# A change to a kernel

A Trainium2 kernel in Tile for eight cores. Each change is traced through the code before it is run; then its result is given, and at the end why.

## The inputs

From the reference program:

~~~python
D_MODEL = 1024
BATCH = 1
SEQ = 2048
DEPTH = 1
N_MEM = 256
GRID_W = 64
HEAD_DIM = 128
D_MIX = 2 * D_MODEL
A_WIDTH = D_MIX // 2
A_HEADS = A_WIDTH // HEAD_DIM
A_KV_HEADS = A_HEADS // 4
A_GROUP = A_HEADS // A_KV_HEADS
A_KV_WIDTH = A_KV_HEADS * HEAD_DIM
Q_BLOCK = 128
ROPE_AXIS_DIM = HEAD_DIM // 2
ROPE_THETA = 10000.0
B_WIDTH = D_MIX // 4
B_HEADS = B_WIDTH // HEAD_DIM
B_QKV_WIDTH = 3 * B_WIDTH
N_DIR = 2
CONV_K = 5
CHUNK = 64
M_WIDTH = D_MIX // 4
M_HEADS = M_WIDTH // HEAD_DIM
IN_WIDTHS = (A_WIDTH, A_KV_WIDTH, A_KV_WIDTH, B_QKV_WIDTH, N_DIR * B_HEADS, N_DIR * B_HEADS, M_WIDTH, D_MIX)
IN_WIDTH = A_WIDTH + 2 * A_KV_WIDTH + B_QKV_WIDTH + 2 * N_DIR * B_HEADS + M_WIDTH + D_MIX
EPS = 1e-6
kernel_name = "hybrid_parallel_axialgqa_gdeltanet_memxattn"
_drawn_inputs = setup_float32
def setup_float32(seed: int = 0) -> dict:
    key = jax.random.key(0)
    ks = jax.random.split(key, 16)
    f32 = jnp.float32
    nrm = lambda k, shp: jax.random.normal(k, shp, f32)
    dt = jnp.exp(jax.random.uniform(ks[8], (DEPTH, N_DIR, B_HEADS), f32, np.log(1e-3), np.log(1e-1)))
    return {
        "x": nrm(ks[0], (BATCH, SEQ, D_MODEL)),
        "mem": nrm(ks[1], (BATCH, N_MEM, D_MODEL)),
        "norm_pre_w": 1.0 + 0.02 * nrm(ks[2], (DEPTH, D_MODEL)),
        "w_in": nrm(ks[3], (DEPTH, D_MODEL, IN_WIDTH)) * D_MODEL ** -0.5,
        "q_norm_w": 1.0 + 0.02 * nrm(ks[4], (DEPTH, HEAD_DIM)),
        "k_norm_w": 1.0 + 0.02 * nrm(ks[5], (DEPTH, HEAD_DIM)),
        "conv_w": nrm(ks[6], (DEPTH, CONV_K, B_QKV_WIDTH)) * CONV_K ** -0.5,
        "a_log": jnp.log(jax.random.uniform(ks[7], (DEPTH, N_DIR, B_HEADS), f32, 1.0, 16.0)),
        "dt_bias": dt + jnp.log(-jnp.expm1(-dt)),
        "delta_norm_w": 1.0 + 0.02 * nrm(ks[9], (DEPTH, HEAD_DIM)),
        "mem_norm_w": 1.0 + 0.02 * nrm(ks[10], (DEPTH, D_MODEL)),
        "w_mem_kv": nrm(ks[11], (DEPTH, D_MODEL, 2 * M_WIDTH)) * D_MODEL ** -0.5,
        "w_out": nrm(ks[12], (DEPTH, D_MIX, D_MODEL)) * D_MIX ** -0.5,
        "norm_post_w": 1.0 + 0.02 * nrm(ks[13], (DEPTH, D_MODEL)),
    }
def setup_float32(seed=0):
    import zlib
    import numpy as np
    out = dict(_drawn_inputs(seed))
    spreads = {}
    factors = {'q_norm_w': 8.0,
     'k_norm_w': 8.0,
     'delta_norm_w': 3.708,
     'mem_norm_w': 8.0,
     'norm_post_w': 3.878}
    for name, (base, spread) in spreads.items():
        noise = np.random.default_rng([zlib.crc32(name.encode()), seed]).standard_normal(out[name].shape)
        drawn = base * np.exp(spread * noise) if base else spread * noise
        out[name] = __import__('jax').numpy.asarray(drawn.astype(out[name].dtype))
    for name, factor in factors.items():
        out[name] = (out[name] * factor).astype(out[name].dtype)
    return out
def setup_inputs():
    return {k: jnp.asarray(v).astype(jnp.bfloat16) for k, v in setup_float32(0).items()}
~~~

## The kernel

This version passes the check below.

~~~python
import math
import ml_dtypes
import numpy as np
import concourse.bass as bass
from concourse import mybir
BF = mybir.dt.bfloat16
F32 = mybir.dt.float32
U16 = mybir.dt.uint16
ACT = mybir.ActivationFunctionType
ALU = mybir.AluOpType
AX = mybir.AxisListType
PSUM = bass.MemoryType.PSUM
GROUP = [list(range(8))]
S = 2048
D = 1024
TOK = 256
NT = 16
EPS = 1e-6
ALL = ("core_a", "core_b", "hbm")
C_MNEG, C_ID, C_BD, C_M5, C_M5T, C_M6T, C_INC = (128 * i for i in range(7))
C_IST = 896
C_MST = 928
C_ROT = 1088
C_SEL = 1216
C_D = 1232
C_W = 1234
def input_shard_spec():
    return {
        "x": (None, ALL, None),
        "w_mem_kv": (None, None, ALL),
        "a_log": (None, "hbm", ("core_a", "core_b")),
        "dt_bias": (None, "hbm", ("core_a", "core_b")),
    }
def _dir_table():
    tab = np.zeros((2, 128, C_W), np.float32)
    r = np.arange(128)
    for d in range(2):
        t = tab[d]
        row, col = r[:, None], r[None, :]
        before = (row < col) if d == 0 else (row > col)
        upto = before | (row == col)
        t[:, C_MNEG : C_MNEG + 128] = np.where(upto, 0.0, -30000.0)
        t[:, C_ID : C_ID + 128] = np.eye(128)
        t[:, C_BD : C_BD + 128] = (row // 32) == (col // 32)
        after = (row > col) if d == 0 else (row < col)
        def lev(l):
            return after & ((row >> l) != (col >> l)) & ((row >> (l + 1)) == (col >> (l + 1)))
        t[:, C_M5 : C_M5 + 128] = lev(5)
        t[:, C_M5T : C_M5T + 128] = lev(5).T
        t[:, C_M6T : C_M6T + 128] = lev(6).T
        t[:, C_INC : C_INC + 128] = upto
        for p in range(128):
            t[p, C_IST + p % 32] = 1.0
        for l in range(5):
            m = lev(l)[:32, :32]
            t[:, C_MST + 32 * l : C_MST + 32 * (l + 1)] = np.tile(m, (4, 1))
        for i in range(128):
            q = (i % 64) // 32
            if q == 0:
                t[i + 32, C_ROT + i] = -1.0
            else:
                t[i - 32, C_ROT + i] = 1.0
        for p in range(64):
            t[p, C_SEL + p // 4] = 1.0
        t[:, C_D] = d
        t[:, C_D + 1] = 1 - d
    return tab.reshape(256, C_W).astype(ml_dtypes.bfloat16)
def _rope_table():
    inv = 10000.0 ** (-np.arange(0, 64, 2, dtype=np.float64) / 64)
    tok = np.arange(S)
    ang = np.zeros((128, S))
    for d in range(128):
        pos = tok // 64 if d < 64 else tok % 64
        ang[d] = pos * inv[d % 32]
    out = np.zeros((8, 128, 2, TOK), np.float32)
    for c in range(8):
        a = ang[:, c * TOK : (c + 1) * TOK]
        out[c, :, 0] = np.cos(a)
        out[c, :, 1] = np.sin(a)
    return out.reshape(1024, 2 * TOK)
def kernel(tc, ins, outs):
    nc = tc.nc
    out = outs[0]
    pe, ve, sc, gp, sy = nc.tensor, nc.vector, nc.scalar, nc.gpsimd, nc.sync
    lowp = nc.allow_low_precision(reason="bf16 operands, fp32 accumulation")
    lowp.__enter__()
    x, mem, w_in = ins["x"], ins["mem"], ins["w_in"]
    dirt = nc.inline_tensor(_dir_table(), name="dirtab")
    ropet = nc.inline_tensor(_rope_table(), name="ropetab")
    pid_s = sy.partition_id()
    dir_a = sc.partition_id() % 2
    import contextlib
    es = contextlib.ExitStack()
    P = es.enter_context(tc.tile_pool(name="main", bufs=1))
    W = es.enter_context(tc.tile_pool(name="wts", bufs=5))
    T2 = es.enter_context(tc.tile_pool(name="tmp2", bufs=2))
    T1 = es.enter_context(tc.tile_pool(name="tmp1", bufs=1))
    T3 = es.enter_context(tc.tile_pool(name="tmp3", bufs=3))
    PS = es.enter_context(tc.tile_pool(name="ps", bufs=2, space=PSUM))
    PT1 = es.enter_context(tc.tile_pool(name="pt1", bufs=1, space=PSUM))
    pd_open = tc.tile_pool(name="pd", bufs=2, space=PSUM)
    PD = pd_open.__enter__()
    def behind(inst, others):
        for o in others:
            tc.add_manual_dep(
                inst.ins, o.ins.name, mybir.DependencyInfo(mybir.DependencyClass.NoSync, mybir.DependencyReason.DATA), reason="activation table order"
            )
        return inst
    early_ln, silus, late_ln, sends, mids, soft = [], [], [], [], [], []
    def acc(name="s"):
        return PS.tile([128, 1024], F32, name=name, tag="s")
    def after(inst, other):
        tc.add_manual_dep(inst.ins, other.ins.name, mybir.DependencyInfo(mybir.DependencyClass.Sync, mybir.DependencyReason.DATA), reason="load behind exchange")
    def wload(col, tick=None):
        t = W.tile([128, 8, 512], BF, name="w", tag="w")
        ld = sy.dma_start(out=t[:], in_=w_in[0].rearrange("(k p) c -> p k c", p=128)[:, :, col : col + 512])
        if tick is not None:
            after(ld, tick)
        return t
    sc.preload_act_table_set("natural_log_exp_and_others")
    xt = P.tile([128, 2, D], BF, name="xt", tag="xt4")
    for t in range(2):
        sy.dma_start(out=xt[:, t, :], in_=x[0, t * 128 : (t + 1) * 128, :])
    cb = P.tile([128, C_W], BF, name="cb")
    sy.dma_start(out=cb[:], in_=dirt[bass.ds((pid_s % 2) * 128, 128), :])
    vec = P.tile([128, 64], BF, name="vec")
    V_PRE, V_MEM, V_Q, V_K, V_DN, V_AL, V_DT, V_CW = 0, 8, 16, 17, 18, 19, 20, 24
    sc.dma_start(out=vec[:, V_PRE : V_PRE + 8], in_=ins["norm_pre_w"][0].rearrange("(k p) -> p k", p=128))
    wab = P.tile([128, 8, 16], BF, name="wab")
    sc.dma_start(out=wab[:], in_=w_in[0].rearrange("(k p) c -> p k c", p=128)[:, :, 3072:3088])
    wq_b = wload(1536)
    sy.dma_start(out=vec[:, V_MEM : V_MEM + 8], in_=ins["mem_norm_w"][0].rearrange("(k p) -> p k", p=128))
    for nm, c in (("q_norm_w", V_Q), ("k_norm_w", V_K), ("delta_norm_w", V_DN)):
        sy.dma_start(out=vec[:, c : c + 1], in_=ins[nm][0].rearrange("(p o) -> p o", o=1))
    sy.dma_start(out=vec[:, V_AL : V_AL + 1], in_=ins["a_log"][0].to_broadcast([128, 1]))
    sy.dma_start(out=vec[:, V_DT : V_DT + 1], in_=ins["dt_bias"][0].to_broadcast([128, 1]))
    wk_b = wload(2048)
    wv_b = wload(2560)
    memt = P.tile([128, 2, D], BF, name="memt", tag="m4")
    sy.dma_start(out=memt[:], in_=mem[0].rearrange("(t p) d -> p t d", p=128))
    wm = P.tile([128, 8, 128], BF, name="wm", tag="w2")
    sy.dma_start(out=wm[:], in_=ins["w_mem_kv"][0].rearrange("(k p) c -> p k c", p=128))
    cwv = ins["conv_w"][0].rearrange("t (s c) -> s c t", s=3)
    for s in range(3):
        sy.dma_start(
            out=vec[:, V_CW + 5 * s : V_CW + 5 * (s + 1)],
            in_=cwv[s, bass.ds((pid_s // 2) * 128, 128), :],
        )
    rope = P.tile([128, 2, TOK], F32, name="rope", tag="r2")
    sy.dma_start(out=rope[:], in_=ropet[bass.ds(pid_s * 128, 128), :].rearrange("p (a b) -> p a b", a=2))
    w_kv = wload(1024)
    w_z = []
    vf = P.tile([128, 64], F32, name="vf")
    ident = cb[:, C_ID : C_ID + 128]
    ones_bf = P.tile([128, 128], BF, name="ones_bf")
    ve.memset(ones_bf[:], 1.0)
    ones_f = P.tile([128, 128], F32, name="ones_f")
    gp.memset(ones_f[:], 1.0)
    dflag = P.tile([128, 2], F32, name="dflag")
    incf = P.tile([128, 128], F32, name="incf")
    epst = P.tile([128, 1], F32, name="epst")
    gp.memset(epst[:], EPS)
    qkvp = P.tile([128, 3, S + 4], BF, name="qkvp", tag="q12")
    ve.memset(qkvp[:, :, 0:2], 0.0)
    ve.memset(qkvp[:, :, S + 2 : S + 4], 0.0)
    with tc.manual_schedule(engines={mybir.EngineType.PE}):
        warm = P.tile([128, 512], BF, name="warm", tag="h4")
        gp.memset(warm[:], 0.0)
        pwarm = acc("pwarm")
        for i in range(14):
            pe.matmul(pwarm[:, 0:512], lhsT=warm[:, 0:128], rhs=warm[:], start=True, stop=True)
        def norm_transpose(src, vcol, name):
            junk = T1.tile([128, D], BF, name="junk", tag="junk")
            ss = P.tile([128, 2], F32, name=name + "ss")
            for t in range(2):
                sc.activation(junk[:], src[:, t, :], ACT.Square, accum_out=ss[:, t : t + 1])
            rs = P.tile([128, 2], F32, name=name + "rs")
            sc.activation(rs[:], ss[:], ACT.Ln, scale=1.0 / D, bias=epst[:])
            early_ln.append(sc.activation(rs[:], rs[:], ACT.Exp, scale=-0.5))
            xs = P.tile([128, 2, D], BF, name=name + "xs", tag="xs4")
            for t in range(2):
                ve.tensor_scalar(out=xs[:, t, :], in0=src[:, t, :], scalar1=rs[:, t : t + 1], scalar2=None, op0=ALU.mult)
            ht = P.tile([128, 8, TOK], BF, name=name + "ht", tag="h4" if name == "x" else "mh4")
            for b in range(2):
                tr = PD.tile([128, 4, TOK], BF, name="trx", tag="d")
                for j in range(4):
                    for t in range(2):
                        k = b * 4 + j
                        pe.transpose(tr[:, j, t * 128 : (t + 1) * 128], xs[:, t, k * 128 : (k + 1) * 128], ident)
                for j in range(4):
                    k = b * 4 + j
                    if b == 0:
                        ve.tensor_scalar(out=ht[:, k, :], in0=tr[:, j, :], scalar1=vf[:, vcol + k : vcol + k + 1], scalar2=None, op0=ALU.mult)
                    else:
                        sc.activation(ht[:, k, :], tr[:, j, :], ACT.Copy, scale=vf[:, vcol + k : vcol + k + 1])
            return ht
        ve.tensor_copy(out=vf[:, 0:8], in_=vec[:, 0:8])
        hT = norm_transpose(xt, V_PRE, "x")
        def proj_T(ps, w, wc, start_col):
            for k in range(8):
                mm = pe.matmul(ps[:, start_col : start_col + TOK], lhsT=w[:, k, wc : wc + 128], rhs=hT[:, k, :], start=(k == 0), stop=(k == 7))
            return mm
        send1 = P.tile([128, 8, 768], BF, name="send1", tag="s12")
        sendab = P.tile([128, 8, 4], F32, name="sendab")
        pab = PD.tile([128, 32], F32, name="pab", tag="d")
        for t in range(2):
            for k in range(8):
                pe.matmul(pab[:, t * 16 : t * 16 + 16], lhsT=hT[:, k, t * 128 : (t + 1) * 128], rhs=wab[:, k, :], start=(k == 0), stop=(k == 7))
        for t in range(2):
            for ab in range(2):
                ve.tensor_copy(
                    out=sendab[:, :, t * 2 + ab].rearrange("p (h d) -> p h d", d=2),
                    in_=pab[:, t * 16 + ab * 8 : t * 16 + ab * 8 + 8].rearrange("p (d h) -> p h d", d=2),
                )
        abr = P.tile([128, 8, 4], F32, name="abr")
        with tc.collective(replica_groups=GROUP, shared_outs=[abr[:]], sems=1) as cc:
            (rsem,) = cc.sems
            i1 = cc.remote_dma_broadcast_einops(abr[:], sendab[:], remote_sem=rsem, rearrange="R p S f -> S p R f")
            cc.wait_inc(rsem, i1, acquire=[abr[:]])
        for s, wt in enumerate((wq_b, wk_b, wv_b)):
            ps = acc()
            for j in range(4):
                proj_T(ps, wt, j * 128, j * TOK)
            for hp in range(2):
                dst = send1[:, hp * 4 : hp * 4 + 4, s * TOK : (s + 1) * TOK].rearrange("p (h d) f -> p h d f", d=2)
                src = ps[:, hp * 512 : hp * 512 + 512].rearrange("p (h f) -> p h f", h=2).unsqueeze(2).to_broadcast([128, 2, 2, TOK])
                if hp == 0:
                    sc.copy(dst, src)
                else:
                    sends.append(ve.tensor_copy(out=dst, in_=src))
        ve.tensor_copy(out=vf[:, 16:21], in_=vec[:, 16:21])
        behind(ve.tensor_copy(out=vf[:, 24:39], in_=vec[:, 24:39]), sends)
        ve.tensor_copy(out=dflag[:], in_=cb[:, C_D : C_D + 2])
        ve.tensor_copy(out=incf[:], in_=cb[:, C_INC : C_INC + 128])
        with tc.collective(replica_groups=GROUP, shared_outs=[qkvp[:]], sems=1, stream=1) as cc:
            (rsem,) = cc.sems
            i2 = cc.remote_dma_broadcast_einops(
                qkvp[:, :, 2 : S + 2], send1[:].rearrange("p S (s f) -> p S s f", s=3), remote_sem=rsem, rearrange="R p S s f -> S p s (R f)"
            )
            cc.wait_inc(rsem, i2, acquire=[qkvp[:]])
        def rope_consts(vcol, scale, name):
            wv = vf[:, vcol : vcol + 1]
            cs = P.tile([128, TOK], BF, name=name + "c")
            ve.tensor_scalar(out=cs[:], in0=rope[:, 0, :], scalar1=wv, scalar2=scale, op0=ALU.mult, op1=ALU.mult)
            rt = P.tile([128, 128], BF, name=name + "r")
            ve.tensor_scalar(out=rt[:], in0=cb[:, C_ROT : C_ROT + 128], scalar1=wv, scalar2=None, op0=ALU.mult)
            sn = P.tile([128, TOK], BF, name=name + "s")
            ve.tensor_scalar(out=sn[:], in0=rope[:, 1, :], scalar1=scale, scalar2=None, op0=ALU.mult)
            return cs, sn, rt
        rk_c = rope_consts(V_K, 1.0, "rk")
        rq_c = rope_consts(V_Q, 128.0**-0.5, "rq")
        def rope_norm(ps, prt, pss, consts, dst, en):
            cs, sn, rt = consts
            raw = T2.tile([128, 512], BF, name="raw", tag="raw")
            (ve.tensor_copy if en is ve else sc.copy)(out=raw[:], in_=ps)
            sq = T2.tile([128, 512], BF, name="sq", tag="sq")
            sc.activation(sq[:], ps, ACT.Square)
            pe.matmul(prt, lhsT=rt[:], rhs=raw[:], start=True, stop=True)
            pe.matmul(pss, lhsT=ones_bf[:], rhs=sq[:], start=True, stop=True)
            rb = T2.tile([128, 512], F32, name="rsb", tag="rsb")
            behind(sc.activation(rb[:], pss, ACT.Ln, scale=1.0 / 128, bias=epst[:]), late_ln)
            ex = sc.activation(rb[:], rb[:], ACT.Exp, scale=-0.5)
            t1 = T2.tile([128, 512], F32, name="rt1", tag="rt1")
            v = lambda a: a.rearrange("p (h f) -> p h f", h=2)
            en.tensor_tensor(out=v(t1[:]), in0=v(raw[:]), in1=cs[:].unsqueeze(1).to_broadcast([128, 2, TOK]), op=ALU.mult)
            t2 = T1.tile([128, 512], F32, name="rt2", tag="junk")
            ve.tensor_tensor(out=v(t2[:]), in0=v(prt), in1=sn[:].unsqueeze(1).to_broadcast([128, 2, TOK]), op=ALU.mult)
            en.tensor_tensor(out=t1[:], in0=t1[:], in1=t2[:], op=ALU.add)
            en.tensor_tensor(out=dst, in0=t1[:], in1=rb[:], op=ALU.mult)
            return ex
        behind(ve.tensor_copy(out=vf[:, 8:16], in_=vec[:, 8:16]), sends[:2])
        mT = norm_transpose(memt, V_MEM, "m")
        send2 = T2.tile([128, 1280], BF, name="send2", tag="pp")
        pm = acc("pm")
        for t in range(2):
            for k in range(8):
                pe.matmul(pm[:, t * 128 : (t + 1) * 128], lhsT=mT[:, k, t * 128 : (t + 1) * 128], rhs=wm[:, k, :], start=(k == 0), stop=(k == 7))
        sc.copy(send2[:, 1024:1280], pm[:, 0:256])
        pk = acc("pk")
        for g in range(2):
            proj_T(pk, w_kv, g * 128, g * TOK)
        pv = acc("pv")
        for t in range(2):
            for k in range(8):
                pe.matmul(pv[:, t * 256 : (t + 1) * 256], lhsT=hT[:, k, t * 128 : (t + 1) * 128], rhs=w_kv[:, k, 256:512], start=(k == 0), stop=(k == 7))
        early_ln.append(rope_norm(pk[:, 0:512], pk[:, 512:1024], pv[:, 512:1024], rk_c, send2[:, 0:512], ve))
        sc.copy(send2[:, 512:1024], pv[:, 0:512])
        kv = P.tile([128, 8, 1280], BF, name="kv")
        with tc.collective(replica_groups=GROUP, shared_outs=[kv[:]], sems=1, stream=2) as cc:
            (rsem,) = cc.sems
            i1 = cc.remote_dma_broadcast_einops(kv[:], send2[:], remote_sem=rsem, repeat="R p f -> S p R f")
            cc.wait_inc(rsem, i1, acquire=[kv[:]])
        abf = abr[:].rearrange("p r (t a) -> p a (r t)", a=2)
        abo = P.tile([128, 2, 16], F32, name="abo")
        abt = P.tile([128, 2, 16], F32, name="abt")
        first = ve.tensor_scalar(out=abo[:], in0=abf, scalar1=dflag[:, 1:2], scalar2=None, op0=ALU.mult)
        behind(first, sends)
        first = ve.tensor_scalar(out=abt[:], in0=abf[:, :, ::-1], scalar1=dflag[:, 0:1], scalar2=None, op0=ALU.mult)
        behind(first, sends)
        ve.tensor_tensor(out=abo[:], in0=abo[:], in1=abt[:], op=ALU.add)
        spx = P.tile([128, 2, 16], F32, name="spx")
        ve.tensor_scalar(out=spx[:, 0, :], in0=abo[:, 0, :], scalar1=vf[:, V_DT : V_DT + 1], scalar2=None, op0=ALU.add)
        ve.tensor_scalar(out=spx[:, 1, :], in0=abo[:, 1, :], scalar1=-1.0, scalar2=None, op0=ALU.mult)
        spa = P.tile([128, 2, 16], F32, name="spa")
        sc.activation(spa[:], spx[:], ACT.Abs)
        sc.activation(spa[:], spa[:], ACT.Exp, scale=-1.0)
        early_ln.append(sc.activation(spa[:], spa[:], ACT.Ln, bias=1.0))
        ve.scalar_tensor_tensor(out=spa[:], in0=spx[:], scalar=0.0, in1=spa[:], op0=ALU.max, op1=ALU.add)
        eal = P.tile([128, 1], F32, name="eal")
        early_ln.append(sc.activation(eal[:], vf[:, V_AL : V_AL + 1], ACT.Exp))
        gt = P.tile([128, 16], F32, name="gt")
        ve.tensor_scalar(out=gt[:], in0=spa[:, 0, :], scalar1=eal[:], scalar2=-1.0, op0=ALU.mult, op1=ALU.mult)
        pg = PD.tile([128, 32], F32, name="pg", tag="d")
        pe.matmul(pg[:, 0:16], lhsT=incf[:], rhs=gt[:], start=True, stop=True)
        pe.matmul(pg[:, 16:32], lhsT=ones_f[:], rhs=gt[:], start=True, stop=True)
        gc = P.tile([128, 32], F32, name="gc")
        ve.tensor_copy(out=gc[:], in_=pg[:])
        dg = P.tile([128, 15, 128], BF, name="dg", tag="d4")
        gp.tensor_tensor(
            out=dg[:], in0=ident.unsqueeze(1).to_broadcast([128, 15, 128]), in1=vf[:, V_CW : V_CW + 15].unsqueeze(2).to_broadcast([128, 15, 128]), op=ALU.mult
        )
        qs = P.tile([128, 3, S], BF, name="qs", tag="s12")
        slot_off = [(dir_a * (15 - 2 * t) + t) * 128 for t in range(NT)]
        for t in range(NT):
            pc = PD.tile([128, 3, 128], F32, name="pc", tag="d")
            for s in range(3):
                for a in range(5):
                    lastc = pe.matmul(pc[:, s, :], lhsT=dg[:, s * 5 + a, :], rhs=qkvp[:, s, t * 128 + a : t * 128 + a + 128], start=(a == 0), stop=(a == 4))
            silus.append(behind(sc.activation(qs[:, :, bass.ds(slot_off[t], 128)], pc[:], ACT.Silu), early_ln))
        tick = silus[0]
        w_q = [wload(0, tick), wload(512, tick)]
        w_mq = wload(3088, tick)
        for i in range(4):
            w_z.append(wload(3600 + 512 * i, tick))
        w_o = []
        for i in range(4):
            t = W.tile([128, 4, D], BF, name="w", tag="w")
            sy.dma_start(out=t[:], in_=ins["w_out"][0, i * 512 : (i + 1) * 512, :].rearrange("(k p) c -> p k c", p=128))
            w_o.append(t)
        npw = P.tile([128, D], BF, name="npw")
        sy.dma_start(out=npw[:], in_=ins["norm_post_w"][0:1, :].to_broadcast([128, D]))
    late_ln.append(behind(sc.preload_act_table_set("natural_log_exp_and_others"), silus))
    lastg = lastc
    sqd = P.tile([128, 2, S], BF, name="sqd", tag="e8")
    pss = PD.tile([128, 32], F32, name="pss2", tag="d")
    behind(sc.activation(sqd[:, 1], qs[:, 1], ACT.Square), late_ln)
    ve.tensor_tensor(out=sqd[:, 0], in0=qs[:, 0], in1=qs[:, 0], op=ALU.mult)
    for s in (0, 1):
        for t in range(NT):
            c = s * 16 + t
            pe.matmul(pss[:, c : c + 1], lhsT=sqd[:, s, t * 128 : (t + 1) * 128], rhs=ones_bf[:, 0:1], start=True, stop=True)
    lnr = P.tile([128, 32], F32, name="lnr")
    behind(sc.activation(lnr[:], pss[:], ACT.Ln, bias=epst[:]), late_ln)
    ve.tensor_scalar(out=lnr[:], in0=lnr[:], scalar1=-0.5, scalar2=None, op0=ALU.mult)
    lnrq, lnrk = lnr[:, 0:16], lnr[:, 16:32]
    crr = P.tile([128, 3, 16], F32, name="crr")
    ve.tensor_tensor(out=crr[:, 0, :], in0=lnrk, in1=gc[:, 0:16], op=ALU.subtract)
    ve.scalar_tensor_tensor(out=crr[:, 1, :], in0=lnrq, scalar=-0.5 * math.log(128.0), in1=gc[:, 0:16], op0=ALU.add, op1=ALU.add)
    ve.tensor_tensor(out=crr[:, 2, :], in0=lnrk, in1=gc[:, 0:16], op=ALU.add)
    ve.tensor_tensor(out=crr[:, 2, :], in0=crr[:, 2, :], in1=spa[:, 1, :], op=ALU.subtract)
    scl = P.tile([128, 5, 16], F32, name="scl")
    ve.tensor_tensor(out=scl[:, 0, :], in0=crr[:, 0, :], in1=gc[:, 16:32], op=ALU.add)
    ve.tensor_copy(out=scl[:, 1:3, :], in_=crr[:, 1:3, :])
    ve.tensor_copy(out=scl[:, 3, :], in_=gc[:, 16:32])
    ve.tensor_scalar(out=scl[:, 4, :], in0=spa[:, 1, :], scalar1=-1.0, scalar2=None, op0=ALU.mult)
    sce = P.tile([128, 5, 16], F32, name="sce")
    mids.append(sc.activation(sce[:], scl[:], ACT.Exp))
    kt_s, r2_s, kb_s, dc_s, bv_s = (sce[:, i, :] for i in range(5))
    r2b = P.tile([128, 16], BF, name="r2b")
    ve.tensor_copy(out=r2b[:], in_=r2_s)
    rows = P.tile([128, 3, 16, 4], BF, name="rows")
    gp.memset(rows[:], 1.0)
    for i, o in ((0, 0), (1, 2), (2, 2)):
        ve.tensor_copy(out=rows[:, i, :, o], in_=crr[:, i, :])
        ve.tensor_tensor(out=rows[:, i, :, o + 1], in0=crr[:, i, :], in1=rows[:, i, :, o], op=ALU.subtract)
    prw = PD.tile([64, 3, 128], BF, name="prw", tag="d")
    for i in range(3):
        pe.transpose(prw[:, i, :], rows[:, i].rearrange("p t f -> p (t f)"), ident)
    r12 = P.tile([64, 256], BF, name="r12")
    ve.tensor_copy(out=r12[:], in_=prw[:, 1:3, :].rearrange("p a b -> p (a b)"))
    ltx = P.tile([64, 16, 128], BF, name="ltx", tag="d4")
    lt0 = P.tile([64, 128], BF, name="lt0")
    ve.tensor_copy(out=lt0[:], in_=prw[:, 0, :])
    for h in range(4):
        hs = slice(h * 4, h * 4 + 4)
        (ve, ve, ve, gp)[h].tensor_tensor(
            out=ltx[:, hs],
            in0=lt0[:].unsqueeze(1).to_broadcast([64, 4, 128]),
            in1=cb[0:64, C_SEL + h * 4 : C_SEL + h * 4 + 4].unsqueeze(2).to_broadcast([64, 4, 128]),
            op=ALU.mult,
        )
    mneg2 = cb[:, C_MNEG : C_MNEG + 128]
    E = P.tile([128, 16, 2, 128], BF, name="E", tag="e8")
    GE = P.tile([128, 16, 2, 128], BF, name="GE", tag="ge8")
    for tp in range(8):
        pe_t = PD.tile([128, 2, 2, 128], F32, name="pet", tag="d")
        for j in range(2):
            t = tp * 2 + j
            dst = pe_t[:, j].rearrange("p a b -> p (a b)")
            pe.matmul(dst, lhsT=ltx[:, t, :], rhs=r12[:], start=True, stop=False)
            pe.matmul(pe_t[:, j], lhsT=ident, rhs=mneg2.unsqueeze(1).to_broadcast([128, 2, 128]), start=False, stop=True)
        mids.append(sc.activation(E[:, tp * 2 : tp * 2 + 2], pe_t[:], ACT.Exp))
        pg_t = PD.tile([128, 2, 2, 128], F32, name="pgt", tag="d")
        for j in range(2):
            t = tp * 2 + j
            ts = slice(t * 128, (t + 1) * 128)
            pe.matmul(pg_t[:, j], lhsT=qs[:, 1, ts], rhs=qs[:, 0:2, ts], start=True, stop=True)
        ve.tensor_tensor(out=GE[:, tp * 2 : tp * 2 + 2], in0=pg_t[:], in1=E[:, tp * 2 : tp * 2 + 2], op=ALU.mult)
    qT = P.tile([128, 8, TOK], BF, name="qT")
    for hb in range(2):
        ps = acc("pq0")
        for j in range(4):
            proj_T(ps, w_q[hb], j * 128, j * TOK)
        ph = acc("pq1")
        for h in range(2):
            cs = slice(h * 512, h * 512 + 512)
            mids.append(rope_norm(ps[:, cs], ps[:, cs], ph[:, cs], rq_c, qT[:, hb * 4 + h * 2 : hb * 4 + h * 2 + 2, :].rearrange("p h f -> p (h f)"), gp))
    q12 = P.tile([128, 3, 16, 128], BF, name="q12", tag="q12")
    LTbd, qhT, uu = q12[:, 0], q12[:, 1], q12[:, 2]
    for h in range(2):
        ts = slice(h * 8, h * 8 + 8)
        ve.tensor_tensor(out=LTbd[:, ts], in0=GE[:, ts, 1, :], in1=cb[:, C_BD : C_BD + 128].unsqueeze(1).to_broadcast([128, 8, 128]), op=ALU.mult)
    mqT = P.tile([128, 4, TOK], BF, name="mqT", tag="w2")
    ps = acc("pmq")
    for j in range(4):
        proj_T(ps, w_mq, j * 128, j * TOK)
    sc.activation(mqT[:].rearrange("p h f -> p (h f)"), ps[:], ACT.Copy, scale=128.0**-0.5)
    mkT = P.tile([128, 4, 256], BF, name="mkT", tag="r2")
    ptr = PT1.tile([128, 4, 256], BF, name="ptm", tag="tr")
    for h in range(4):
        for mt in range(2):
            behind(pe.transpose(ptr[:, h, mt * 128 : (mt + 1) * 128], kv[:, h, 1024 + mt * 128 : 1024 + (mt + 1) * 128], ident), [lastg])
    ve.tensor_copy(out=mkT[:], in_=ptr[:])
    x3 = P.tile([128, 3, 16, 32], BF, name="x3", tag="xt4")
    Xst, XTs, Yn = x3[:, 0], x3[:, 1], x3[:, 2]
    Xbd = P.tile([128, 16, 128], BF, name="Xbd", tag="m4")
    XTb = P.tile([128, 16, 128], BF, name="XTb", tag="xs4")
    gp.tensor_copy(out=Xst, in_=cb[:, C_IST : C_IST + 32].unsqueeze(1).to_broadcast([128, 16, 32]))
    bd4 = cb[:, C_BD : C_BD + 128].rearrange("p (b c) -> p b c", b=4)
    def expand(dst, src, t0, n):
        for t in range(t0, t0 + n, n):
            ve.tensor_tensor(
                out=dst[:, t : t + n].rearrange("p t (b c) -> p t b c", b=4),
                in0=src[:, t : t + n].unsqueeze(2).to_broadcast([128, n, 4, 32]),
                in1=bd4.unsqueeze(1).to_broadcast([128, n, 4, 32]),
                op=ALU.mult,
            )
    for l in range(5):
        msk = cb[:, C_MST + 32 * l : C_MST + 32 * (l + 1)].bitcast(U16)
        for h in range(2):
            t0 = h * 8
            ts = slice(t0, t0 + 8)
            mb = msk.unsqueeze(1).to_broadcast([128, 8, 32])
            py = PD.tile([128, 8, 32], F32, name="py", tag="d")
            for t in range(t0, t0 + 8):
                pe.matmul(py[:, t - t0, :], lhsT=LTbd[:, t, :], rhs=Xst[:, t, :], start=True, stop=True)
            sc.activation(Yn[:, ts], py[:], ACT.Copy, scale=-1.0)
            if l == 0:
                ve.copy_predicated(Xst[:, ts], mb, Yn[:, ts])
            else:
                pz = PD.tile([128, 8, 32], F32, name="pz", tag="d")
                for t in range(t0, t0 + 8):
                    pe.matmul(pz[:, t - t0, :], lhsT=XTb[:, t, :], rhs=Yn[:, t, :], start=True, stop=True)
                ve.copy_predicated(Xst[:, ts], mb, pz[:])
            ve.transpose(XTs[:, ts].rearrange("p t c -> p (t c)"), Xst[:, ts].rearrange("p t c -> p (t c)"))
            expand(XTb, XTs, t0, 8)
            if l == 4:
                expand(Xbd, Xst, t0, 8)
    Y5 = P.tile([128, 16, 128], BF, name="Y5", tag="mh4")
    m5 = cb[:, C_M5 : C_M5 + 128].bitcast(U16).unsqueeze(1).to_broadcast([128, 4, 128])
    m5t = cb[:, C_M5T : C_M5T + 128].bitcast(U16).unsqueeze(1).to_broadcast([128, 4, 128])
    m6t = cb[:, C_M6T : C_M6T + 128].bitcast(U16).unsqueeze(1).to_broadcast([128, 4, 128])
    def grp():
        return PD.tile([128, 4, 128], F32, name="pgrp", tag="d")
    for lev in (5, 6):
        for q in range(4):
            ts = slice(q * 4, q * 4 + 4)
            py = grp()
            for j in range(4):
                pe.matmul(py[:, j, :], lhsT=GE[:, q * 4 + j, 1, :], rhs=Xbd[:, q * 4 + j, :], start=True, stop=True)
            sc.activation(Y5[:, ts], py[:], ACT.Copy, scale=-1.0)
            if lev == 5:
                pz = grp()
                for j in range(4):
                    pe.matmul(pz[:, j, :], lhsT=XTb[:, q * 4 + j, :], rhs=Y5[:, q * 4 + j, :], start=True, stop=True)
                ve.copy_predicated(Xbd[:, ts], m5, pz[:])
            pz = grp()
            for j in range(4):
                pe.matmul(pz[:, j, :], lhsT=Y5[:, q * 4 + j, :], rhs=XTb[:, q * 4 + j, :], start=True, stop=True)
            ve.copy_predicated(XTb[:, ts], m5t if lev == 5 else m6t, pz[:])
    kvb = P.tile([128, 2, 16, 128], BF, name="kvb", tag="e8")
    kbt, vbt = kvb[:, 0], kvb[:, 1]
    ktl = P.tile([128, 16, 128], BF, name="ktl", tag="d4")
    wT = P.tile([128, 16, 128], BF, name="wT", tag="m4")
    wtok = P.tile([128, 16, 128], BF, name="wtok", tag="mh4")
    MT = P.tile([128, 16, 128], BF, name="MT", tag="xt4")
    for q in range(4):
        ts = slice(q * 4, q * 4 + 4)
        ptr = PD.tile([128, 2, 4, 128], BF, name="ptr", tag="d")
        for j in range(4):
            t = q * 4 + j
            for s in range(2):
                pe.transpose(ptr[:, s, j, :], qs[:, 1 + s, t * 128 : (t + 1) * 128], ident)
        def bc(a):
            return a[:, ts].unsqueeze(2).to_broadcast([128, 4, 128])
        ve.tensor_tensor(out=kbt[:, ts], in0=ptr[:, 0], in1=bc(kb_s), op=ALU.mult)
        ve.tensor_tensor(out=ktl[:, ts], in0=ptr[:, 0], in1=bc(kt_s), op=ALU.mult)
        ve.tensor_tensor(out=vbt[:, ts], in0=ptr[:, 1], in1=bc(bv_s), op=ALU.mult)
        pq = grp()
        for j in range(4):
            t = q * 4 + j
            pe.matmul(pq[:, j, :], lhsT=r2b[:, t : t + 1].to_broadcast([128, 128]), rhs=ident, start=True, stop=True)
        ve.tensor_tensor(out=qhT[:, ts], in0=pq[:], in1=qs[:, 0, q * 512 : (q + 1) * 512].rearrange("p (a b) -> p a b", a=4), op=ALU.mult)
    for q in range(4):
        ts = slice(q * 4, q * 4 + 4)
        pu = grp()
        for j in range(4):
            t = q * 4 + j
            pe.matmul(pu[:, j, :], lhsT=XTb[:, t, :], rhs=vbt[:, t, :], start=True, stop=True)
        sc.copy(uu[:, ts], pu[:])
        pw = grp()
        for j in range(4):
            t = q * 4 + j
            pe.matmul(pw[:, j, :], lhsT=kbt[:, t, :], rhs=XTb[:, t, :], start=True, stop=True)
        sc.copy(wT[:, ts], pw[:])
        pw = grp()
        for j in range(4):
            t = q * 4 + j
            pe.matmul(pw[:, j, :], lhsT=XTb[:, t, :], rhs=kbt[:, t, :], start=True, stop=True)
        sc.copy(wtok[:, ts], pw[:])
        pw = grp()
        for j in range(4):
            t = q * 4 + j
            pe.matmul(pw[:, j, :], lhsT=wtok[:, t, :], rhs=ktl[:, t, :], start=True, stop=True)
        sc.activation(MT[:, ts], pw[:], ACT.Copy, scale=-1.0)
    send3 = P.tile([128, S], BF, name="send3", tag="e8")
    st_f = [P.tile([128, 128], F32, name=f"stf{i}") for i in range(2)]
    st = P.tile([128, 16, 128], BF, name="st", tag="mh4")
    gp.memset(st_f[0][:], 0.0)
    gp.memset(st[:, 0], 0.0)
    for t in range(NT):
        sf, sfn = st_f[t % 2], st_f[(t + 1) % 2]
        if t < NT - 1:
            p3 = PD.tile([128, 128], F32, name="p3", tag="d")
            pe.matmul(p3[:], lhsT=ktl[:, t, :], rhs=uu[:, t, :], start=True, stop=False)
            pe.matmul(p3[:], lhsT=MT[:, t, :], rhs=st[:, t], start=False, stop=True)
            dct = dc_s[:, t : t + 1]
            ve.scalar_tensor_tensor(out=st[:, t + 1], in0=sf[:], scalar=dct, in1=p3[:], op0=ALU.mult, op1=ALU.add)
            ve.scalar_tensor_tensor(out=sfn[:], in0=sf[:], scalar=dct, in1=p3[:], op0=ALU.mult, op1=ALU.add)
        if t % 4 == 3:
            ts = slice(t - 3, t + 1)
            p1 = grp()
            for j in range(4):
                pe.matmul(p1[:, j, :], lhsT=wT[:, t - 3 + j, :], rhs=st[:, t - 3 + j], start=True, stop=True)
            vn = T2.tile([128, 4, 128], BF, name="vn", tag="vn")
            ve.tensor_tensor(out=vn[:], in0=uu[:, ts], in1=p1[:], op=ALU.subtract)
            p2 = grp()
            for j in range(4):
                pe.matmul(p2[:, j, :], lhsT=st[:, t - 3 + j], rhs=qhT[:, t - 3 + j, :], start=True, stop=False)
                pe.matmul(p2[:, j, :], lhsT=vn[:, j], rhs=GE[:, t - 3 + j, 0, :], start=False, stop=True)
            for j in range(4):
                sc.copy(send3[:, bass.ds(slot_off[t - 3 + j], 128)], p2[:, j, :])
    rec3 = P.tile([128, 8, TOK], BF, name="rec3", tag="s12")
    with tc.collective(replica_groups=GROUP, shared_outs=[rec3[:]], sems=1) as cc:
        (rsem,) = cc.sems
        i1 = cc.remote_dma_broadcast_einops(rec3[:], send3[:].rearrange("p (S f) -> p S f", S=8), remote_sem=rsem, rearrange="R p S f -> S p R f")
        cc.wait_inc(rsem, i1, acquire=[rec3[:]])
    mixT = P.tile([128, 16, TOK], BF, name="mixT")
    pd_open.__exit__(None, None, None)
    PX = es.enter_context(tc.tile_pool(name="px", bufs=1, space=PSUM))
    def finish(po, rsum, blk0, qt):
        rinv = T2.tile([128, 4], F32, name="rinv", tag="rinv")
        ve.reciprocal(out=rinv[:], in_=rsum)
        rib = T2.tile([128, 4], BF, name="rib", tag="rib")
        ve.tensor_copy(out=rib[:], in_=rinv[:])
        pr = PT1.tile([128, 4, 128], F32, name="pr", tag="tr")
        for h in range(4):
            pe.matmul(pr[:, h, :], lhsT=rib[:, h : h + 1].to_broadcast([128, 128]), rhs=ident, start=True, stop=True)
        gt_ = T1.tile([128, 4, 128], F32, name="gtt", tag="junk")
        qsl = slice(qt * 128, (qt + 1) * 128)
        ve.tensor_tensor(out=gt_[:], in0=pr[:], in1=gz[:, blk0 : blk0 + 4, qsl], op=ALU.mult)
        ve.tensor_tensor(out=mixT[:, blk0 : blk0 + 4, qsl], in0=po[:], in1=gt_[:], op=ALU.mult)
    gz = P.tile([128, 16, TOK], BF, name="gz")
    def gate(b):
        ps = slot(f"z{b}")
        for j in range(4):
            proj_T(ps, w_z[b], j * 128, j * TOK)
        sc.copy(gz[:, 4 * b : 4 * b + 4, :].rearrange("p h f -> p (h f)"), ps[:])
        give(f"z{b}")
    def open_gates():
        for b in range(2):
            behind(sc.activation(gz[:, 8 * b : 8 * b + 8], gz[:, 8 * b : 8 * b + 8], ACT.Silu), mids)
        sc.preload_act_table_set("natural_log_exp_and_others")
    def recall_scores(qt):
        ps = slot(f"pm{qt}")
        for h in range(4):
            pe.matmul(ps[:, h * 256 : (h + 1) * 256], lhsT=mqT[:, h, qt * 128 : (qt + 1) * 128], rhs=mkT[:, h, :], start=True, stop=True)
        nm = T2.tile([128, 4], F32, name="nmm", tag="nmm")
        ve.tensor_reduce(out=nm[:], in_=ps[:].rearrange("p (h m) -> p h m", h=4), axis=AX.X, op=ALU.max, negate=True)
        return ps, nm
    def recall_weights(qt, ps, nm):
        rsum = T2.tile([128, 4], F32, name="rsm", tag="rsm")
        pmT = T1.tile([128, 2, 4, 128], BF, name="pmT", tag="pmT")
        pm_ = T2.tile([128, 4, 256], BF, name="pms", tag="pp")
        for h in range(4):
            sc.activation(pm_[:, h, :], ps[:, h * 256 : (h + 1) * 256], ACT.Exp, bias=nm[:, h : h + 1], accum_out=rsum[:, h : h + 1])
        give(f"pm{qt}")
        ptr = PT1.tile([128, 2, 4, 128], BF, name="ptm2", tag="tr")
        for h in range(4):
            for mt in range(2):
                pe.transpose(ptr[:, mt, h, :], pm_[:, h, mt * 128 : (mt + 1) * 128], ident)
        ve.tensor_copy(out=pmT[:], in_=ptr[:])
        return rsum, pmT
    def recall_values(qt, rsum, pmT):
        po = PT1.tile([128, 4, 128], F32, name="po", tag="po")
        for h in range(4):
            for mt in range(2):
                pe.matmul(po[:, h, :], lhsT=kv[:, 4 + h, 1024 + mt * 128 : 1024 + (mt + 1) * 128], rhs=pmT[:, mt, h, :], start=(mt == 0), stop=(mt == 1))
        finish(po, rsum[:], 12, qt)
    x2 = P.tile([128, 2, D], BF, name="x2", tag="xt4")
    sy.dma_start(out=x2[:], in_=x[0].rearrange("(t p) d -> p t d", p=128))
    ov = out[0].rearrange("(r q p) d -> q p r d", r=8, q=2)
    pys = [None, None]
    maxes = []
    LATE = 11
    def delta_out():
        obv = P.tile([128, 2, 4, TOK], F32, name="obv", tag="q12")
        ob, orv = obv[:, 0], obv[:, 1]
        r3 = rec3[:].rearrange("p (h d) f -> p h d f", d=2)
        behind(ve.tensor_tensor(out=ob, in0=r3[:, :, 0, :], in1=r3[:, :, 1, :], op=ALU.add), maxes)
        yield
        osq = T2.tile([128, 4, TOK], BF, name="osq", tag="fin")
        sc.activation(osq[:], ob, ACT.Square)
        for b in range(2):
            ps = PT1.tile([128, 512], F32, name="pob", tag="tr")
            pe.matmul(ps[:], lhsT=ones_bf[:], rhs=osq[:, 2 * b : 2 * b + 2].rearrange("p h f -> p (h f)"), start=True, stop=True)
            sc.activation(orv[:, 2 * b : 2 * b + 2].rearrange("p h f -> p (h f)"), ps[:], ACT.Ln, scale=1.0 / 128, bias=epst[:])
        yield
        sc.activation(orv, orv, ACT.Exp, scale=-0.5)
        yield
        ve.scalar_tensor_tensor(out=ob, in0=ob, scalar=vf[:, V_DN : V_DN + 1], in1=orv, op0=ALU.mult, op1=ALU.mult)
        ve.tensor_tensor(out=mixT[:, 8:12, :], in0=ob, in1=gz[:, 8:12, :], op=ALU.mult)
    def project(qt, blocks):
        if pys[qt] is None:
            py = slot(f"py{qt}")
            pys[qt] = [py[:, 0:512], py[:, 512:1024]]
        for b in blocks:
            for c in range(2):
                pe.matmul(
                    pys[qt][c],
                    lhsT=mixT[:, b, qt * 128 : (qt + 1) * 128],
                    rhs=w_o[b // 4][:, b % 4, c * 512 : (c + 1) * 512],
                    start=(b == 12),
                    stop=(b == (11 if qt == 0 else 7)),
                )
    def emit(qt):
        ss = T2.tile([128, 2], F32, name="oss", tag="oss")
        junk = T1.tile([128, 2, 512], BF, name="ojk", tag="junk")
        for c in range(2):
            sc.activation(junk[:, c], pys[qt][c], ACT.Square, accum_out=ss[:, c : c + 1])
        rs = T2.tile([128, 1], F32, name="ors", tag="ors")
        ve.tensor_tensor(out=rs[:], in0=ss[:, 0:1], in1=ss[:, 1:2], op=ALU.add)
        sc.activation(rs[:], rs[:], ACT.Ln, scale=1.0 / D, bias=epst[:])
        sc.activation(rs[:], rs[:], ACT.Exp, scale=-0.5)
        yo = T2.tile([128, D], F32, name="yo", tag="pp")
        fin = T2.tile([128, D], BF, name="fin", tag="fin")
        for c in range(2):
            cs = slice(c * 512, (c + 1) * 512)
            ve.scalar_tensor_tensor(out=yo[:, cs], in0=pys[qt][c], scalar=rs[:], in1=npw[:, cs], op0=ALU.mult, op1=ALU.mult)
            ve.tensor_tensor(out=fin[:, cs], in0=yo[:, cs], in1=x2[:, qt, cs], op=ALU.add)
            ev = P.tile([128, 8, 512], BF, name=f"ev{qt}{c}", tag="e8" if c == 0 else "ge8")
            with tc.collective(replica_groups=GROUP, shared_outs=[ev[:]], sems=1, stream=1 + c) as cc:
                (rsem,) = cc.sems
                i1 = cc.remote_dma_broadcast_einops(ev[:], fin[:, cs], remote_sem=rsem, repeat="R p f -> S p R f")
                cc.wait_inc(rsem, i1, acquire=[ev[:]])
            sy.dma_start(out=ov[qt, :, :, cs], in_=ev[:])
    free = ["s", "s"]
    held = {}
    def slot(name):
        kind = free.pop(0)
        t = acc(name) if kind == "s" else PX.tile([128, 1024], F32, name=name, tag="x")
        held[name] = kind
        return t
    def give(name):
        free.append(held.pop(name))
    units = [{} for _ in range(16)]
    ahead = [0]
    def scores(limit):
        while free and ahead[0] < limit:
            i = ahead[0]
            ahead[0] += 1
            u, c = i // 2, i % 2
            un = units[u]
            qt, g, h = u // 8, (u // 4) % 2, u % 4
            if c == 0:
                un["mx"] = T3.tile([128, 2], F32, name="mx", tag="mx")
                un["nm"] = T3.tile([128, 1], F32, name="nma", tag="nma")
                un["ps"] = []
            ps = slot(f"sc{i}")
            for k in range(2):
                r = 4 * c + 2 * k
                pe.matmul(
                    ps[:, k * 512 : (k + 1) * 512].rearrange("p (r f) -> p r f", r=2),
                    lhsT=qT[:, g * 4 + h, qt * 128 : (qt + 1) * 128],
                    rhs=kv[:, r : r + 2, g * 256 : (g + 1) * 256],
                    start=True,
                    stop=True,
                )
            maxes.append(ve.tensor_reduce(out=un["mx"][:, c : c + 1], in_=ps[:], axis=AX.X, op=ALU.max))
            un["ps"].append(ps)
            if c == 1:
                ve.tensor_reduce(out=un["nm"][:], in_=un["mx"][:], axis=AX.X, op=ALU.max, negate=True)
    def weigh(u, c):
        un = units[u]
        sc.activation(un["pp"][:, c * 1024 : (c + 1) * 1024], un["ps"][c][:], ACT.Exp, bias=un["nm"][:], accum_out=un["r2"][:, c : c + 1])
        give(f"sc{2 * u + c}")
    def flip(u, b):
        un = units[u]
        un["tr"] = PT1.tile([128, 8, 128], BF, name="tr", tag="tr")
        for j in range(8):
            kt = b * 8 + j
            pe.transpose(un["tr"][:, j, :], un["pp"][:, kt * 128 : (kt + 1) * 128], ident)
    def keep(u, b, eng):
        un = units[u]
        (sc.copy if eng is sc else ve.tensor_copy)(un["pT"][:, b * 8 : b * 8 + 8, u % 2, :], un["tr"][:])
    def values(u, half):
        un = units[u]
        g, h = (u // 4) % 2, u % 4
        if h == 1 and half == 0:
            un["po"] = PT1.tile([128, 4, 128], F32, name="po", tag="po")
        elif h == 3:
            un["po"] = units[u - 2]["po"]
        for kt in range(half * 8, half * 8 + 8):
            r, t = kt // 2, kt % 2
            pe.matmul(
                un["po"][:, h - 1 : h + 1, :],
                lhsT=kv[:, r, 512 + t * 256 + g * 128 : 512 + t * 256 + (g + 1) * 128],
                rhs=un["pT"][:, kt],
                start=(kt == 0),
                stop=(kt == 15),
            )
        if half == 1 and h == 3:
            finish(un["po"], un["rsum"][:], g * 4, u // 8)
    dout = delta_out()
    first = [12, 13, 14, 15, 0, 1, 2, 3, 8, 9, 10, 11]
    with tc.manual_schedule(engines={mybir.EngineType.PE, mybir.EngineType.Activation, mybir.EngineType.DVE}):
        scores(2)
        for u in range(16):
            un = units[u]
            un["rsum"] = T2.tile([128, 4], F32, name="rsa", tag="rsa") if u % 4 == 0 else units[u - 1]["rsum"]
            un["pT"] = T2.tile([128, 16, 2, 128], BF, name="pT", tag="pT") if u % 2 == 0 else units[u - 1]["pT"]
            un["r2"] = T3.tile([128, 2], F32, name="r2", tag="r2")
            un["pp"] = T2.tile([128, S], BF, name="pp", tag="pp")
            if u == LATE:
                free.append("x")
            lim = min(32, 2 * u + 5)
            if u == 4:
                open_gates()
            weigh(u, 0)
            if 0 <= u - LATE <= 3:
                project(0, [12, 13, 14, 15, 0, 1, 2, 3, 4, 5, 6, 7, 8, 9, 10, 11][4 * (u - LATE) : 4 * (u - LATE) + 4])
            if u == 15:
                emit(0)
                give("py0")
                project(1, first)
            scores(lim)
            flip(u, 0)
            weigh(u, 1)
            if u < 4:
                gate(u)
            if u in (5, 9):
                ps, nm = recall_scores(u // 8)
            else:
                scores(lim)
            keep(u, 0, sc)
            pair = u - 1 - u % 2
            if u in (5, 9):
                rm, pmT = recall_weights(u // 8, ps, nm)
                scores(lim)
            if pair > 0:
                values(pair, u % 2)
            if u in (5, 9):
                recall_values(u // 8, rm, pmT)
            flip(u, 1)
            keep(u, 1, sc if u < LATE or u % 4 == 1 else ve)
            ve.tensor_tensor(out=un["rsum"][:, u % 4 : u % 4 + 1], in0=un["r2"][:, 0:1], in1=un["r2"][:, 1:2], op=ALU.add)
            if u >= LATE - 2:
                next(dout, None)
        values(15, 0)
        values(15, 1)
        project(1, [4, 5, 6, 7])
        emit(1)
    es.close()
    lowp.__exit__(None, None, None)
~~~

## The check

Each version is built for the chip and then run in the instruction-level simulator with its race detector on. The run must end, and the outputs must be finite and agree with the reference within bounds. A version can fail by a data race, a semaphore race, a deadlock, NaN or inf, wrong values, a read of memory that it has not written, or a refusal by the build. The simulator fills memory that was never written with NaN and refuses most reads of bytes that still belong to an earlier tile. Tile gives a tile its slot at its first write; tiles of one tag take their slots in the order in which the code first writes them, while other ready work may be reordered; a deadlock over slots is found when the kernel is built. The race detector takes semaphore waits and drains, with what follows from them, as order. Queue order serves between TensorE's matmuls and transposes, except in the row-tile case below; on another engine it does not order a compute instruction's write after an earlier compute instruction's read, whatever the distance. It also counts as data races, when nothing orders them, two engines on one PSUM bank and 32-partition quadrant, reads included; two matmuls from different row tiles of one tiling mode into one bank and quadrant; and two Pool instructions in which different Q7 cores both read or both write the same 16 partitions, the cores being counted from each operand's start partition. A wait on an engine's compute instruction covers its earlier compute instructions. Most reads of SBUF or PSUM bytes last written under another tensor's name are refused, padding included.

## Change 1, to the kernel above

~~~diff
--- before.py
+++ after.py
@@ -623,6 +623,7 @@
     pys = [None, None]
     maxes = []
     LATE = 11
+    RECALL = (6, 10)
     def delta_out():
         obv = P.tile([128, 2, 4, TOK], F32, name="obv", tag="q12")
         ob, orv = obv[:, 0], obv[:, 1]
@@ -723,6 +724,13 @@
     def keep(u, b, eng):
         un = units[u]
         (sc.copy if eng is sc else ve.tensor_copy)(un["pT"][:, b * 8 : b * 8 + 8, u % 2, :], un["tr"][:])
+    def settle(u):
+        if u >= 0:
+            keep(u, 1, sc if u < LATE or u % 4 == 1 else ve)
+        if u > 2 and u % 4 == 1:
+            close(u - 2)
+    def close(u):
+        finish(units[u]["po"], units[u]["rsum"][:], ((u // 4) % 2) * 4, u // 8)
     def values(u, half):
         un = units[u]
         g, h = (u // 4) % 2, u % 4
@@ -739,8 +747,6 @@
                 start=(kt == 0),
                 stop=(kt == 15),
             )
-        if half == 1 and h == 3:
-            finish(un["po"], un["rsum"][:], g * 4, u // 8)
     dout = delta_out()
     first = [12, 13, 14, 15, 0, 1, 2, 3, 8, 9, 10, 11]
     with tc.manual_schedule(engines={mybir.EngineType.PE, mybir.EngineType.Activation, mybir.EngineType.DVE}):
@@ -757,37 +763,38 @@
             if u == 4:
                 open_gates()
             weigh(u, 0)
+            settle(u - 1)
+            if u >= LATE - 2:
+                next(dout, None)
             if 0 <= u - LATE <= 3:
                 project(0, [12, 13, 14, 15, 0, 1, 2, 3, 4, 5, 6, 7, 8, 9, 10, 11][4 * (u - LATE) : 4 * (u - LATE) + 4])
             if u == 15:
                 emit(0)
                 give("py0")
                 project(1, first)
-            scores(lim)
+            if u in RECALL:
+                ps, nm = recall_scores(u // 8)
+            else:
+                scores(lim)
             flip(u, 0)
             weigh(u, 1)
             if u < 4:
                 gate(u)
-            if u in (5, 9):
-                ps, nm = recall_scores(u // 8)
-            else:
-                scores(lim)
+            scores(lim)
             keep(u, 0, sc)
-            pair = u - 1 - u % 2
-            if u in (5, 9):
+            if u in RECALL:
                 rm, pmT = recall_weights(u // 8, ps, nm)
                 scores(lim)
+                recall_values(u // 8, rm, pmT)
+            flip(u, 1)
+            pair = u - 1 - u % 2
             if pair > 0:
                 values(pair, u % 2)
-            if u in (5, 9):
-                recall_values(u // 8, rm, pmT)
-            flip(u, 1)
-            keep(u, 1, sc if u < LATE or u % 4 == 1 else ve)
             ve.tensor_tensor(out=un["rsum"][:, u % 4 : u % 4 + 1], in0=un["r2"][:, 0:1], in1=un["r2"][:, 1:2], op=ALU.add)
-            if u >= LATE - 2:
-                next(dout, None)
+        settle(15)
         values(15, 0)
         values(15, 1)
+        close(15)
         project(1, [4, 5, 6, 7])
         emit(1)
     es.close()
~~~

### Trace

1. Hunks in order.
 - `RECALL = (6, 10)` is added; it replaces the literal `(5, 9)`.
 - `settle(u)` and `close(u)` are added: the second-half `keep` (reads `tr`, writes `pT`), and `finish` (reads `po` and `rsum`, takes a `pr` tile of PT1 tag `tr`, writes `mixT`).
 - `values` loses its `finish` call.
 - The loop body is reordered. `settle(u - 1)` and `next(dout, None)` follow `weigh(u, 0)`. `recall_scores` takes the first `scores` place. `recall_values` moves ahead of `values`, and `values` goes after `flip(u, 1)`.
 - The tail gains `settle(15)` and `close(15)`.

2. PSUM space. PS has two tiles of 4 KiB, so four banks. PT1 tags `tr` and `po` have one bank each, and PX has two. That makes eight, and the change adds no tag or shape. `pr` is 4*128*4 = 2 KiB, `tr` is 8*128*2 = 2 KiB.

3. Does the Python slot list `free` ever run empty at a `slot()` call? Start: `scores(2)` leaves `free` empty with `ahead` = 2.
 - u=0: `weigh(0,0)` gives sc0. `settle(-1)` does nothing, because both guards fail. `scores(5)` takes sc2. `weigh(0,1)` gives sc1, `gate(0)` takes and gives, and the next `scores` takes sc3. At the end `ahead` = 4 and `free` is empty.
 - Each ordinary trip begins with `ahead` = 2u+2.
 - u=6: `ahead` = 14. `weigh(6,0)` gives sc12, and `recall_scores(0)` takes that slot as pm0. `weigh(6,1)` gives sc13 and `scores(17)` takes sc14. `recall_weights` gives pm0 back and the next `scores` takes sc15. `ahead` = 16, which is what u=7 needs.
 - u=10 goes the same way, 22 to 24 under the limit 25.
 - u=11: "x" is appended to an empty list, then `weigh(11,0)` appends "s". `project` pops "x" for py0, so `py0` lies in PX.
 - u=15: all 32 score tiles are already out. `weigh(15,0)` leaves ["s"], `give("py0")` adds "x", and py1 pops "s". No call meets an empty list.

4. Tag `tr` has one slot. Can a second tile be first written while an earlier one still has a reader later in the code? For trip u=6 the order is: `keep(5,1)` reads the tile of `flip(5,1)`; `close(3)` writes and reads `pr`; `flip(6,0)`; `keep(6,0)`; `ptm2` and its copy to `pmT`; `pr` inside `recall_values`; `flip(6,1)`. The last tile stays open over `values(5,0)` and `weigh(7,0)` until `keep(6,1)` at the top of trip 7. Between them stand only `values` (tag `po`), the row-sum add and `weigh`; none takes `tr`. `units[u]["tr"]` is overwritten by `flip(u,1)` only after `keep(u,0)`, and `settle(u-1)` reads the other unit's entry. `delta_out`'s two `pob` tiles (trip 10) follow `settle(9)` and come before `flip(10,0)`. No cycle.

5. Tag `po` also has one slot, and `finish` has now moved a trip later. Group of units 0 to 3: first write `values(1,0)` at u=2, then u=3, `values(3,0)` at u=4, `values(3,1)` at u=5. The reader `close(3)` comes from `settle(5)` at u=6. The next `po` is `recall_values(0)` later in u=6, with its own `finish`. After that `values(5,0)` takes a new one, still in u=6.
 Units 4 to 7: `values(7,1)` at u=9, `close(7)` at u=10, recall at u=10, then `values(9,0)`.
 Units 8 to 11: `values(11,1)` at u=13, `close(11)` at u=14, then `values(13,0)` later in u=14.
 Last: `values(13,1)` at u=15, `values(15,0)`, `values(15,1)`, `close(15)`. With recall still at u=5 the slot would have been held past its next request; moving `RECALL` to 6 and 10 removes that.

6. Does `values` read `pT` before the delayed `keep`? At u=2, `keep(1,1)` runs in `settle(1)` and `values(1,0)` comes at the end of the trip. At u=4, `keep(3,1)` precedes `values(3,0)`. At the tail `settle(15)` precedes `values(15,0)`. Slot reuse: unit 4's `pT` takes the slot of units 0 and 1 at `keep(4,0)` in u=4, and its last reader `values(1,1)` was in u=3. Unit 6's takes that of units 2 and 3, last read by `values(3,1)` in u=5. Both releases come earlier in the code.

7. `rsum` has two slots. `close(3)` reads the first tile at u=6; units 8 to 11 first write that slot at the end of u=8. `close(7)` reads the second at u=10; unit 12 writes it at the end of u=12. All four columns are written, since unit 3's column is added at the end of u=3. `close(15)` follows the last add.

8. Tag `pp`, two slots. At u=6, pp(6) is written, and pp(5) was last read by `flip(5,1)` in u=5, so `pm_` has a slot. At u=7 `pm_` has been transposed. At u=15, `yo` of `emit(0)` takes pp(14)'s slot, last read in u=14. Tag `junk` has one slot and every `gtt` is consumed within its `finish`.

9. Accumulation in `po`: each `start` clears the written bits of the bank's written quadrants, not the data, as the Trainium skill's page on PSUM (Partial Sum Buffer) states. The h=1 group ends with `kt == 15` in u=3 before the h=3 group starts in u=4, so its sums stay readable. The transposes now standing nearby go to `tr`, another bank.

10. Does `project` read `mixT` before it is written? Blocks 12 to 15 of qt 0 come at u=6 (6//8 = 0), of qt 1 at u=10 (10//8 = 1). `close(3)` writes blocks 0 to 3 at u=6, `close(7)` blocks 4 to 7 at u=10. `project(0)` reads them at u=11, 12, 13. Delta blocks 8 to 11 need the fourth `next`: u=9, 10, 11, 12; `project` reads them at u=14. For qt 1, `close(11)` at u=14 writes blocks 0 to 3 before `project(1, first)` at u=15, and `close(15)` writes 4 to 7 before `project(1, [4, 5, 6, 7])`. `gz` is opened at u=4, before `close(3)`.

11. Engine order under the manual schedule. PE, Activation and DVE follow the code, so a cycle needs an instruction that depends on a later one. Activation runs `weigh(u,0)` and then, where it is on `sc`, `keep(u-1,1)`; `weigh(u,0)` needs score tiles and `nm` issued before trip u, and a `pp` slot whose last reader is in an earlier trip. PE's `flip(u,0)` waits for that `keep`, which is earlier. The first `delta_out` step is put behind `maxes` already emitted. No backward edge is found, and cross-engine reads remain Tile dependencies.

12. Operands: `keep` on `sc` or `ve` reads PSUM and writes SBUF as before; `close` adds no new form.

13. Weighing. No fault was found. The riskiest new access is the delayed read of `po` in `close(u - 2)` beside the next `po` tile; `RECALL = (6, 10)`, with `settle(u - 1)` ahead of `recall_values` and `values`, closes it. The version is expected to finish with the same sums.

Verdict before the run: it passes the check (chance of passing: 92 in 100).

### Result

The version passed the check.

## Why change 1 passed

A near version deadlocked:

~~~text
concourse.bass_interp.DeadlockException: Deadlock detected!
Tile pob_2574 (needed by I-2575, InstMatmult from kernel.py::636) is waiting for a slot of tag 'tr' of pool 'pt1' (bufs=1); all of that tag's slots are held by tr_2553.
If the tiles on a line above must be live at the same time, raise bufs= for their tag or give some of them another tag.
Core 0, ins I-2576, InstActivation from kernel.py::637 deadlocked waiting for instruction I-2575, InstMatmult from kernel.py::636 to complete in instruction I-2576
Core 0, ins I-2578, InstMatmult from kernel.py::636 deadlocked waiting for instruction I-2575, InstMatmult from kernel.py::636 to start in instruction I-2578
[cut]
~~~

From that version to this one (the hunks that bear on the fault; 3 others are left out):

~~~diff
--- before.py
+++ after.py
@@ -762,4 +765,6 @@
             weigh(u, 0)
             settle(u - 1)
+            if u >= LATE - 2:
+                next(dout, None)
             if 0 <= u - LATE <= 3:
                 project(0, [12, 13, 14, 15, 0, 1, 2, 3, 4, 5, 6, 7, 8, 9, 10, 11][4 * (u - LATE) : 4 * (u - LATE) + 4])
@@ -768,29 +773,27 @@
                 give("py0")
                 project(1, first)
-            scores(lim)
+            if u in RECALL:
+                ps, nm = recall_scores(u // 8)
+            else:
+                scores(lim)
             flip(u, 0)
             weigh(u, 1)
             if u < 4:
                 gate(u)
-            if u in (5, 9):
-                ps, nm = recall_scores(u // 8)
-            else:
-                scores(lim)
+            scores(lim)
             keep(u, 0, sc)
-            pair = u - 1 - u % 2
-            if u in (5, 9):
+            if u in RECALL:
                 rm, pmT = recall_weights(u // 8, ps, nm)
                 scores(lim)
+                recall_values(u // 8, rm, pmT)
             flip(u, 1)
+            pair = u - 1 - u % 2
             if pair > 0:
                 values(pair, u % 2)
-            if u in (5, 9):
-                recall_values(u // 8, rm, pmT)
             ve.tensor_tensor(out=un["rsum"][:, u % 4 : u % 4 + 1], in0=un["r2"][:, 0:1], in1=un["r2"][:, 1:2], op=ALU.add)
-            if u >= LATE - 2:
-                next(dout, None)
         settle(15)
         values(15, 0)
         values(15, 1)
+        close(15)
         project(1, [4, 5, 6, 7])
         emit(1)
~~~

The likeliest place to break is PT1's tag `tr`, which has one slot. `settle` moves `keep(u, 1)` into the next trip, so the tile of `flip(u, 1)` stays held across the trip's end. What saves the version is `next(dout, None)` standing right after `settle(u - 1)`. The second step, which writes `pob`, runs at u=10 after `keep(9, 1)` and before `flip(10, 0)`.

The near version kept `next(dout, None)` at the trip's end, after `flip(u, 1)`. At u=10 the `pob` matmul (I-2575) then asks for the slot held by `tr_2553`, by code order the tile of `flip(10, 1)`. Its reader, `keep(10, 1)`, is an `sc.copy` because 10 < LATE, and stands later on Activation, behind the `Ln` (I-2576) that waits for I-2575. With Activation under `manual_schedule`, that is a cycle.

The near version's `pr` tiles also followed `flip(u, 1)`, but only PE and DVE waited on them. At u=5, 9 and 13 `keep` is on `sc`, so Activation could still free the slot.

The message shows the slot still held; a tag's slot passes on only after its holder's last use, here the read in `keep(10, 1)`.

On a chip. No chip run of this version is shown, and a pass in the simulator leaves that open.

The trace in hindsight. The forecast was right. Step 4 decided it: "follow `settle(9)` and come before `flip(10,0)`" is exactly the ordering whose absence deadlocked the near version; step 11 supports it for engine order. Recounted: `next` does work at u=9, 10, 11, 12, with `pob` on the second; `ahead` goes 14 to 16 at u=6 and 22 to 24 at u=10; `project` reads blocks 8 to 11 at u=14. Step 13 ranks `po` as the riskiest access, while the near run shows that `tr` around `pob` was the live danger; step 4 had closed it. The pass settles the slot and race doubts in the checker only.

To carry over. When a tile's last read is moved into the next loop trip, list every other user of its one-slot tag between the write and that read, generators resumed in the loop included, and check whether the engine doing the read must first wait on one of them.
